# A change to a kernel

A Trainium2 kernel in raw Bass for eight cores. Each change is traced through the code before it is run; then its result is given, and at the end why.

## The inputs

From the reference program:

~~~python
D_MODEL = 1024
BATCH = 32
SEQ = 2048
DEPTH = 1
GRID_W = 64
CTX_LEN = 256
D_FF = 2816
D_CONV = 1024
CONV_WIDTH = 31
GLA_HEADS = 4
GLA_DK = 128
GLA_DV = 256
GLA_LOWRANK = 16
GLA_TAU = 16.0
GLA_CHUNK = 64
N_MOD = 9
EPS = 1e-6
QK_W = GLA_HEADS * GLA_DK
V_W = GLA_HEADS * GLA_DV
IN_SPLITS = (2 * D_CONV, QK_W, QK_W, V_W, V_W, GLA_LOWRANK, GLA_LOWRANK, D_MODEL, D_MODEL)
D_IN = 2 * D_CONV + 2 * QK_W + 2 * V_W + 2 * GLA_LOWRANK + 2 * D_MODEL
kernel_name = 'hybrid_conv_gla_macaron_dit_layer'
def setup_inputs(seed: int = 0) -> dict:
    key = jax.random.key(seed)
    ks = jax.random.split(key, 32)
    f32 = jnp.float32
    D, L = D_MODEL, DEPTH
    def nrm(k, shape, scale):
        return jax.random.normal(k, shape, f32) * scale
    def gain(k, shape):
        return 1.0 + 0.05 * jax.random.normal(k, shape, f32)
    return {
        'x': nrm(ks[0], (BATCH, SEQ, D), 1.0),
        'c': nrm(ks[1], (BATCH, D), 1.0),
        'ctx': nrm(ks[2], (BATCH, CTX_LEN, D), 1.0),
        'c_ctx': nrm(ks[3], (D,), 1.0),
        'w_mod': nrm(ks[4], (L, D, N_MOD * D), 0.5 * D ** -0.5),
        'b_mod': nrm(ks[5], (L, N_MOD * D), 0.01),
        'g_ffn1': gain(ks[6], (L, D)),
        'w1_gu': nrm(ks[7], (L, D, 2 * D_FF), D ** -0.5),
        'w1_down': nrm(ks[8], (L, D_FF, D), D_FF ** -0.5),
        'g_mix': gain(ks[9], (L, D)),
        'w_in': nrm(ks[10], (L, D, D_IN), D ** -0.5),
        'dw_weight': nrm(ks[11], (L, CONV_WIDTH, D_CONV), CONV_WIDTH ** -0.5),
        'dw_bias': nrm(ks[12], (L, D_CONV), 0.01),
        'conv_ln_g': gain(ks[13], (L, D_CONV)),
        'conv_ln_b': nrm(ks[14], (L, D_CONV), 0.01),
        'w_conv_out': nrm(ks[15], (L, D_CONV, D), D_CONV ** -0.5),
        'w_alpha_f': nrm(ks[16], (L, GLA_LOWRANK, QK_W), GLA_LOWRANK ** -0.5),
        'b_alpha_f': nrm(ks[17], (L, QK_W), 0.1),
        'w_alpha_b': nrm(ks[18], (L, GLA_LOWRANK, QK_W), GLA_LOWRANK ** -0.5),
        'b_alpha_b': nrm(ks[19], (L, QK_W), 0.1),
        'gla_norm_g': gain(ks[20], (L, V_W)),
        'w_gla_out': nrm(ks[21], (L, V_W, D), V_W ** -0.5),
        'w_out': nrm(ks[22], (L, D, D), D ** -0.5),
        'g_ffn2': gain(ks[23], (L, D)),
        'w2_gu': nrm(ks[24], (L, D, 2 * D_FF), D ** -0.5),
        'w2_down': nrm(ks[25], (L, D_FF, D), D_FF ** -0.5),
        'g_final': gain(ks[26], (D,)),
    }
~~~

## The kernel

This version passes the check below. Parts that the changes do not touch are left out, as marked.

~~~python
import numpy as np
from contextlib import ExitStack
from collections import deque
import concourse.bass as bass
import concourse.mybir as mybir
from concourse.bass_utils import run_bass_kernel_spmd
F32 = mybir.dt.float32
BF16 = mybir.dt.bfloat16
AF = mybir.ActivationFunctionType
ALU = mybir.AluOpType
ENGS = ("pe", "act", "dve", "pool", "sp")
NDMASEM = {"pe": 1, "act": 8, "dve": 1, "pool": 8, "sp": 24}
# ... lines 13 to 21 left out
NG = 84
TBL_SILU, TBL_EXP, TBL_LNEXP = 1, 2, 4
FUNC_SETS = {AF.Silu: TBL_SILU, AF.Tanh: TBL_SILU | TBL_EXP, AF.Exp: TBL_EXP | TBL_LNEXP, AF.Ln: TBL_LNEXP}
ANY_SET = TBL_SILU | TBL_EXP | TBL_LNEXP
class T:
    __slots__ = ("w", "r", "psum")
    def __init__(self, psum=False):
        self.w = None
        self.r = []
        self.psum = psum
class Op:
    __slots__ = ("eng", "fn", "idx", "waits", "inc", "dma", "sem", "semval", "vc", "cnt", "fin")
# ... lines 34 to 37 left out
        self.dma = dma
# ... lines 39 to 44 left out
        self.fin = 0.0
class Prog:
# ... lines 47 to 52 left out
    def add(self, eng, fn, reads=(), writes=(), dma=False):
# ... lines 54 to 88 left out
        for key, (val, o) in best.items():
            if clk.get(key, -1) >= val:
                continue
            op.waits.append(o)
# ... lines 93 to 112 left out
    def emit_one(self, e, eng, sems, dsems):
# ... lines 114 to 116 left out
        for o in self.ops[e]:
# ... lines 118 to 133 left out
            if ins is None:
# ... lines 135 to 137 left out
            elif o.inc:
                ins.then_inc(sems[e], 1)
def squeeze_ops(ops):
# ... lines 141 to 146 left out
    return [o for _, o in best.values()]
class Buf:
# ... lines 149 to 161 left out
    def take(self):
# ... lines 163 to 168 left out
        for _ in range(self.nts):
            t = T(self.psum)
            t.r = list(ops)
            self.ts.append(t)
    def drop(self):
        ops = list(self.hist)
        for t in self.ts:
            if t.w is not None:
                ops.append(t.w)
# ... lines 178 to 183 left out
class Pool:
    def __init__(self, name, bufs):
        self.name = name
        self.fr = deque(bufs)
        self.n = len(bufs)
        self.bufs = list(bufs)
    def take(self, n):
        got = [b for b in self.fr if b.free()][:n]
        if len(got) < n:
            return None
        for b in got:
            self.fr.remove(b)
            b.take()
        return got
    def rel(self, b):
        b.drop()
        self.fr.append(b)
# ... lines 201 to 210 left out
class Merge:
    BIAS = {(e, n): b for e, b in (("act", 1.5), ("dve", 0.7)) for n in (5, 6, 7)}
    LAT = {"pe": 0.25, "act": 0.2, "dve": 0.15, "pool": 0.2, "sp": 0.1}
    def __init__(self, P):
        self.P = P
        self.run_ = []
        self.blk = []
        self.flags = set()
# ... lines 219 to 225 stand in the diff
        self.new = []
        self.log = []
    def spawn(self, gen, pp=0, po=2):
        self.seq += 1
        self.new.append(Task(gen, pp, po, self.seq))
    def flag(self, *k):
        self.flags.add(k)
    def step(self, t, val):
# ... lines 234 to 237 left out
        while True:
            if x[0] == "op":
# ... lines 240 to 242 left out
                for _, rd, wr in x[3]:
                    for tl in rd:
                        o = tl.w
                        if o is not None:
                            f = o.fin + (0.1 if o.eng != eng or o.dma else 0.0)
                            if f > r:
                                r = f
                        if tl.psum:
                            for o in tl.r:
                                if o.eng != eng and o.fin > r:
                                    r = o.fin
                    for tl in wr:
                        o = tl.w
                        if o is not None and (o.eng != eng or o.dma) and o.fin + 0.1 > r:
                            r = o.fin + 0.1
                        for o in tl.r:
                            if (o.eng != eng or o.dma) and o.fin + 0.1 > r:
                                r = o.fin + 0.1
                t.ready = r
                self.run_.append(t)
# ... lines 263 to 265 left out
            if got is None:
                self.blk.append(t)
# ... lines 268 to 272 left out
    def attempt(self, x):
# ... lines 274 to 276 left out
        if got is None:
            return None
        return got[0] if x[2] == 1 else got
    def settle(self):
        while True:
# ... lines 282 to 287 left out
            if self.blk:
                old, self.blk = self.blk, []
                old.sort(key=lambda t: (t.po, t.seq))
                for t in old:
                    got = self.attempt(t.want)
                    if got is None:
                        self.blk.append(t)
# ... lines 295 to 299 left out
    def go(self):
        P = self.P
        self.settle()
        while self.run_:
            best = None
            bk = None
            for t in self.run_:
# ... lines 307 to 314 left out
                if bk is None or k < bk:
# ... lines 316 to 320 left out
            e, dur, items, nb, sets = x[1], x[2], x[3], x[4], x[5]
# ... lines 322 to 328 left out
            if nb is not None:
                (fn, rd, wr) = items[0]
                op = P.add(e, fn, rd, wr, dma=True)
                self.free[e] = s + dur
                if e == "pool":
                    self.cast_free = max(s + 1.2, self.cast_free) + nb / 220e3
# ... lines 335 to 343 stand in the diff
                fin = end + self.LAT[e]
                for (fn, rd, wr) in items:
                    op = P.add(e, fn, rd, wr)
                    op.fin = fin
            self.step(best, None)
            self.settle()
        if self.blk:
            raise RuntimeError("stuck: " + "; ".join(str(t.want[1] if t.want[0] == "wait" else t.want[1].name) for t in self.blk[:12]))
def op(eng, dur, items, sets=0):
    return ("op", eng, dur, items, None, sets)
def build(nseq, NT, NCX):
    assert NT % 512 == 0 and NCX % 128 == 0 and NCX <= 512
    NTT = NT // 512
    NXB = NT // 128
    NCB = NCX // 128
    TOK = NT + NCX
    NCOL = nseq + 1
# ... lines 361 to 367 left out
    cT_d = dram_in("cT", [128, 8, NCOL])
# ... lines 369 to 385 left out
    M = Merge(P)
    es = ExitStack()
    with es:
# ... lines 389 to 399 left out
        def sb(name, shape, dt):
            off = cur[0]
            cur[0] += nbytes(shape, dt)
            assert cur[0] <= SB_END, f"SBUF overflow at {name}: {cur[0]}"
            return at(name, shape, dt, off)
        allbufs = []
        def mkbuf(name, views, off, nts=1):
            h = {}
            size = 0
            for k, (shape, dt, o) in views.items():
                h[k] = at(f"{name}_{k}", shape, dt, off + o)
                size = max(size, o + nbytes(shape, dt))
            b = Buf(off, size, nts, False, h)
            allbufs.append(b)
            return b
        def mkpool(name, n, views, nts=1, base=None):
            bufs = []
            for i in range(n):
                off = cur[0] if base is None else base[0]
                b = mkbuf(f"{name}{i}", views, off, nts)
                if base is None:
                    cur[0] += b.size
                    assert cur[0] <= SB_END, f"SBUF overflow at {name}: {cur[0]}"
                else:
                    base[0] += b.size
                bufs.append(b)
            return Pool(name, bufs)
        cst = sb("cst", [128, 4, 128], F32)
        ident = cst[:, 0, :]
        ident_bf = sb("ident_bf", [128, 128], BF16)
        maskF = sb("maskF", [128, 128], BF16)
        maskB = sb("maskB", [128, 128], BF16)
        smF = sb("smF", [128, 512], BF16)
        ones_bf = sb("ones_bf", [128, 128], BF16)
        kc_ = sb("kconst", [128, 4], F32)
        vecs = sb("vecs", [128, 144], F32)
        dwc = sb("dwc", [128, 8, 32], F32)
        walh = sb("walh", [96, 2, 512], BF16)
# ... lines 438 to 444 stand in the diff
        t_SC = [[T() for _ in range(3)] for _ in range(NCOL)]
        V_GF1, V_GMIX, V_GF2, V_GFIN, V_DWB, V_LNG, V_LNB, V_NBA, V_BMOD = 0, 8, 16, 24, 32, 40, 48, 56, 64
        eps_ap = kc_[:, 0:1]
# ... lines 448 to 453 stand in the diff
        banks = []
        for i in range(8):
            h = es.enter_context(nc.psum_tensor(f"pb{i}", [128, 512], F32))
            banks.append(Buf(i, 1, 1, True, {"f": h}))
        PD = Pool("PD", banks[0:4])
        PG = Pool("PG", banks[4:7])
        PS = Pool("PS", banks[7:8])
        wide = [Buf(i, 1, 1, True, banks[i].h) for i in range(7)]
        for i in range(7):
            wide[i].over.append(banks[i])
            banks[i].over.append(wide[i])
        PA = Pool("PA", wide)
        NJH = NJ // 2
        WR = mkpool("WR", 7, {"g": ([128, 8, 256], BF16, 0), "d": ([128, NJH, 128], BF16, 0)})
        f512 = {"f": ([128, 512], F32, 0), "b": ([128, 512], BF16, 0)}
        EV = mkpool("EV", 4, f512)
        NM = mkpool("NM", 9, f512)
        arena = cur[0]
        p = [arena]
        HP = mkpool("hF", 1, {"b": ([128, NJ, 512], BF16, 0)}, NJ, p)
        c8 = {"b": ([128, 8, 512], BF16, 0)}
        moff = arena + 6 * 2048 + 2 * max(TOK, 2304) + 2048 + 4096
        p[0] = max(p[0], moff)
        moff = p[0]
        OP_ = mkpool("OG", 1, c8, 8, p)
        p[0] += 16384
        UP = mkpool("uF", 2, c8, 8, p)
        XP = mkpool("X", 2, {"f": ([128, 8, 512], F32, 0)}, 8, p)
        end_ac = p[0]
# ... lines 483 to 493 stand in the diff
        UCP = mkpool("uC", 1, {"b": ([128, 8, NCX], BF16, 0)}, 8, p)
        assert p[0] <= moff + 3 * 8192
        p = [arena]
        QKP = mkpool("QK", 6, {"q": ([128, 512], BF16, 0), "k": ([128, 512], BF16, 1024)}, 2, p)
        HL = mkpool("HL", 1, {"b": ([96, max(TOK, 2304)], BF16, 0)}, NTT + 1, p)
        KT = mkpool("KT", 2, {"b": ([128, 4, 128], BF16, 0)}, 1, p)
        RP = mkpool("R", 4, {"f": ([128, 256], F32, 0)}, 1, p)
        ZR = mkpool("ZR", 3, {"b": ([128, 512], BF16, 0)}, 1, p)
        ZS = mkpool("ZS", 2, {"b": ([128, 4, 544], BF16, 0)}, 4, p)
        CO = mkpool("CO", 2, {"b": ([128, 512], BF16, 0)}, 1, p)
        WD = mkpool("WD", 2, {"b": ([128, 4, 8, 32], BF16, 0)}, 1, p)
        VP = mkpool("V", 8, {"v": ([128, 4, 256], BF16, 0)}, 2, p)
        dv = {"q": ([128, 512], BF16, 0), "k": ([128, 512], BF16, 1024), "s": ([128, 4, 256], BF16, 2048)}
        DB = mkpool("DB", 5, dv, 6, p)
        DF = mkpool("DF", 2, dv, 6, p)
        SS = mkpool("SS", 2, {"f": ([128, 16], F32, 0)}, 3, p)
        MK = mkpool("MK", 3, {"b": ([128, 4, 128], BF16, 0)}, 1, p)
        ON = mkpool("ON", 1, {"b": ([128, 4, 256], BF16, 0)}, 4, p)
        GO = mkpool("GO", 2, {"b": ([128, 2, 512], BF16, 0)}, 1, p)
        end_b = p[0]
        cur[0] = max(end_ac, end_b + 8192)
        build.report = dict(arena=arena, ac=end_ac - arena, b=end_b - arena, top=cur[0], limit=SB_END)
        assert cur[0] <= SB_END, f"SBUF overflow: {build.report}"
        for i, a in enumerate(allbufs):
            for b in allbufs[i + 1:]:
                if a.off < b.off + b.size and b.off < a.off + a.size:
                    a.over.append(b)
                    b.over.append(a)
        sems = {e: es.enter_context(nc.semaphore(f"s_{e}")) for e in ENGS}
        dsems = {e: [es.enter_context(nc.semaphore(f"d_{e}{i}")) for i in range(NDMASEM[e])] for e in ENGS}
        def dma(q, nb, out, in_, reads=(), writes=(), **kw):
            return ("op", q, 0.1 if q != "pool" else 1.0,
                    [(lambda e: e.dma_start(out=out, in_=in_, **kw), reads, writes)], nb, 0)
        def mmi(out, lhsT, rhs, start, stop, reads, writes):
            return (lambda e: e.matmul(out, lhsT, rhs, start=start, stop=stop), reads, writes)
        def tri(out, in_, idn, reads, writes):
            return (lambda e: e.transpose(out, in_, idn), reads, writes)
        def act(out, in_, func, reads, writes, bias=None, scale=None, n=512, accum=None):
            kw = {}
            na = 0
            if bias is not None:
                kw["bias"] = bias
                na += 1
            if scale is not None:
                kw["scale"] = scale
                if not isinstance(scale, float):
                    na += 1
            if accum is not None:
                kw["accum_out"] = accum
                na += 1
            return op("act", 0.15 + n * 0.000834 + 0.1 * na,
                      [(lambda e: e.activation(out, in_, func, **kw), reads, writes)], FUNC_SETS.get(func, 0))
        def vdur(n, rate=1.0):
            return (n / rate + 150) / 960.0
        def tt(out, in0, in1, o, reads, writes, n=512, rate=1.0, eng="dve"):
            d = vdur(n, rate) if eng == "dve" else 0.1 + n * 0.0027
            return op(eng, d, [(lambda e: e.tensor_tensor(out, in0, in1, o), reads, writes)])
        def stt(out, in0, scalar, in1, op0, op1, reads, writes, n=512):
            return op("dve", vdur(n) + 0.06, [(lambda e: e.scalar_tensor_tensor(out=out, in0=in0, scalar=scalar, in1=in1, op0=op0, op1=op1),
                                               reads, writes)])
        def vcopy(out, in_, reads, writes, n=512, rate=1.0, eng="dve"):
            d = vdur(n, rate) if eng == "dve" else 0.15 + n * 0.0011
# ... lines 556 to 558 left out
        def wait(*k):
            return ("wait", k)
        MMU = 0.2158
        def mdur(n, w):
            return n * max(w / 2400.0 + 0.0025, 0.05)
        t_wg = [T() for _ in range(NG)]
        t_wdn = [T() for _ in range(16)]
        t_wm = [T() for _ in range(18)]
        t_et = [[[T() for _ in range(NTT + 1)] for _ in range(2)] for _ in range(2)]
        t_z = [[T() for _ in range(NTT)] for _ in range(8)]
        t_zpad = T()
        t_cvs = [[T() for _ in range(8)] for _ in range(NTT)]
        t_ogs = [[T() for _ in range(NH)] for _ in range(NTT)]
        t_x1 = [[T() for _ in range(4)] for _ in range(NTT)]
        t_out = []
        def ref_g(i):
            return ("g", i)
        def ref_d(i):
            return ("d", i)
# ... lines 578 to 591 stand in the diff
            wcnt[0] += 1
            yield wait("w", n)
            b, r = wq.pop(n)
# ... lines 595 to 611 stand in the diff
            sq = None
            for c in range(8):
                if flagk is not None:
                    yield wait(*flagk, c)
                if c == 0:
                    yield act(acc.h["f"][:, :W], src(c), AF.Square, [ts[c]], [acc.t], n=W)
# ... lines 618 to 620 left out
                if sq is not None:
# ... lines 622 to 629 left out
        def rstd_of(sm, W):
            ps = yield acq(PS)
            yield op("pe", mdur(1, W), [mmi(ps.h["f"][:, :W], ones_bf[:], sm.h["b"][:, :W], True, True, [t_c, sm.t], [ps.t])])
            NM.rel(sm)
            rs = yield acq(NM)
            yield act(rs.h["f"][:, :W], ps.h["f"][:, :W], AF.Ln, [ps.t, t_c], [rs.t], bias=eps_ap, n=W)
# ... lines 636 to 638 left out
        def modulate(dst, tdst, src, ts, rs, W, A, Bv, tsc):
            prev = None
            for c in range(8):
                tmp = yield acq(NM)
                yield tt(tmp.h["f"][:, :W], src(c), rs.h["f"][:, :W], ALU.mult, [ts[c], rs.t], [tmp.t], n=W)
                if prev is not None:
                    pc, pt = prev
                    yield act(dst(pc), pt.h["f"][:, :W], AF.Identity, [pt.t, tsc], [tdst(pc)], bias=Bv[:, pc:pc + 1], scale=A[:, pc:pc + 1], n=W)
                    NM.rel(pt)
                prev = (c, tmp)
            pc, pt = prev
            yield act(dst(pc), pt.h["f"][:, :W], AF.Identity, [pt.t, tsc], [tdst(pc)], bias=Bv[:, pc:pc + 1], scale=A[:, pc:pc + 1], n=W)
            NM.rel(pt)
            NM.rel(rs)
        info = {}
        def ainfo(s, ti):
            isx = ti < NTT
            return isx, (512 if isx else NCX), (s if isx else nseq), (ti * 512 if isx else NT)
        def load_x(s, ti, X, q="sp"):
            isx, W, col, tok0 = ainfo(s, ti)
            xf = X.h["f"]
            if isx:
                for c in range(0, 8, 2):
                    yield dma("sp", 524288, xf[:, c:c + 2, :], x_d[s, ti, :, c:c + 2, :], writes=X.ts[c:c + 2])
            else:
                yield dma("sp", 4096 * W, xf[:, :, :W], ctx_d[s], writes=X.ts)
        def late_x(s, ti):
            X = yield acq(XP)
            yield from load_x(s, ti, X)
            info[("A", s, ti)][0] = X
            M.flag("X", "A", s, ti)
# ... lines 670 to 679 stand in the diff
            sm = yield from norm_sum(lambda c: xf[:, c, :W], X.ts, W)
            rs = yield from rstd_of(sm, W)
            if s == 0:
                yield wait("sc", 0)
            u = yield acq(UP if isx else UCP)
            uf = u.h["b"]
            info[("A", s, ti)] = [X, u]
            yield from modulate(lambda c: uf[:, c, :W], lambda c: u.ts[c], lambda c: xf[:, c, :W], X.ts, rs, W,
                                SC[:, col, 0, :], SC[:, col, 1, :], t_SC[col][0])
            M.flag("u", "A", s, ti)
            if late:
                UTX.rel(X)
                u2_free()
                M.spawn(late_x(s, ti), 0, 6)
            else:
# ... lines 695 to 701 stand in the diff
                t.r = t.r + ops
            M.flag("u2free")
        def post_a(s, ti):
            isx, W, col, tok0 = ainfo(s, ti)
            X, u = info.pop(("A", s, ti))
            xf = X.h["f"]
            sm = yield from norm_sum(lambda c: xf[:, c, :W], X.ts, W, ("res", "A", s, ti))
            if isx:
                for c in range(0, 8, 2):
                    yield dma("sp", 524288, x1_s[ti, :, c:c + 2, :], xf[:, c:c + 2, :], reads=X.ts[c:c + 2], writes=[t_x1[ti][c // 2]])
            rs = yield from rstd_of(sm, W)
            if s == 0:
                yield wait("sc", 1)
                yield wait("u2free")
            yield from modulate(lambda c: U2T[:, c, tok0:tok0 + W], lambda c: t_U2[ti], lambda c: xf[:, c, :W], X.ts, rs, W,
                                SC[:, col, 3, :], SC[:, col, 4, :], t_SC[col][1])
            (XP if isx else XCP).rel(X)
            M.flag("u2", s, ti)
        def ev_gu(hb, j, pa, W, key):
            sa = yield acq(EV)
            yield act(sa.h["f"][:, :W], pa.h["f"][:, :W], AF.Silu, [pa.t], [sa.t], n=W)
# ... lines 723 to 725 left out
            yield tt(hb.h["b"][:, j, :W], sa.h["f"][:, :W], pb.h["f"][:, :W], ALU.mult, [sa.t, pb.t], [hb.ts[j]], n=W)
            PA.rel(pb)
            EV.rel(sa)
            M.flag(*key, "h", j)
        def ev_dn(X, o, pd, W, G, tsc, key):
            xf = X.h["f"]
            yield stt(xf[:, o, :W], pd.h["f"][:, :W], G[:, o:o + 1], xf[:, o, :W], ALU.mult, ALU.add, [pd.t, tsc, X.ts[o]], [X.ts[o]], n=W)
            PA.rel(pd)
            M.flag("res", *key, o)
        def refs_ffn(which):
            return [ref_g((G_GU1, G_GU2)[which] + j) for j in range(NJ)] + [ref_d(2 * (which * 8 + o) + e) for o in range(8) for e in range(2)]
        def ffn(mem, which, after=None):
            for (key, W, col, hb, up) in mem:
                yield wait("u", *key)
            for j in range(NJ):
                wb = yield from wnext(ref_g((G_GU1, G_GU2)[which] + j))
                wt = wb.h["g"]
                for (key, W, col, hb, up) in mem:
# ... lines 744 to 746 left out
                    yield op("pe", mdur(8, W), [mmi(pa.h["f"][:, :W], wt[:, kc, 0:128], uf[:, kc, :W], kc == 0, kc == 7, [wb.t, u.ts[kc]], [pa.t]) for kc in range(8)])
                    M.spawn(ev_gu(hb, j, pa, W, key), 1, 0)
                    pb = yield acq(PA)
                    yield op("pe", mdur(8, W), [mmi(pb.h["f"][:, :W], wt[:, kc, 128:256], uf[:, kc, :W], kc == 0, kc == 7, [wb.t, u.ts[kc]], [pb.t]) for kc in range(8)])
                    info[(key, "pb", j)] = pb
                    M.flag(*key, "pb", j)
# ... lines 753 to 757 left out
            st = {}
            def dn(n, j0, j1):
                o, (key, W, col, hb, up) = units[n]
                wb, pd = st[n]
                return op("pe", mdur(j1 - j0, W), [mmi(pd.h["f"][:, :W], wb[j // NJH].h["d"][:, j % NJH, :], hb.h["b"][:, j, :W], j == 0, j == NJ - 1, [wb[j // NJH].t, hb.ts[j]], [pd.t])
                                                   for j in range(j0, j1)])
            def get(n):
                if n % nm == 0:
                    k2 = 2 * (which * 8 + units[n][0])
                    w0 = yield from wnext(ref_d(k2))
                    w1 = yield from wnext(ref_d(k2 + 1))
                    wb = (w0, w1)
                else:
                    wb = st[n - 1][0]
                pd = yield acq(PA)
                st[n] = (wb, pd)
            def done(n):
                o, (key, W, col, hb, up) = units[n]
                wb, pd = st[n]
# ... lines 777 to 798 left out
        def u2r(kc, t0, W):
            return U2T[:, kc, t0:t0 + W]
        def a_groups(s):
            xs = list(range(NTT - 1, -1, -1))
            if s == 0:
                g = [xs[:2]] + [[t] for t in xs[2:]]
                if len(g) > 1:
                    g[-1].append(NTT)
                else:
                    g.append([NTT])
                return g
            return [[NTT, xs[0]]] + [[t] for t in xs[1:]]
        late_tile = (0, NTT - 3) if NTT > 3 else None
        def phase_a(s):
            hb = yield acq(HP)
            gr = a_groups(s)
            for n, g in enumerate(gr):
                if n + 1 < len(gr):
                    for ti in gr[n + 1]:
# ... lines 818 to 821 left out
                for n2, ti in enumerate(g):
                    isx, W, col, tok0 = ainfo(s, ti)
                    if not isx:
                        yield wait("u", "A", s, ti)
                        hp = HCP
                        hc = yield acq(hp)
                    elif n2 == 1 and g[0] < NTT:
                        hp = HP2
                        hc = yield acq(hp)
                    mem.append((("A", s, ti), W, col, hb if isx and hp is not HP2 else hc, UP if isx else UCP))
# ... lines 832 to 843 stand in the diff
        border = [NTT] + list(range(NTT - 1, -1, -1))
        def ev_lr(ps, hl, s, ti, t0, W):
            hv = hl.h["b"]
            yield act(hv[0:96, t0:t0 + W], ps.h["f"][0:96, :W], AF.Copy, [ps.t], [hl.ts[ti]], n=W)
            yield tt(hv[64:96, t0:t0 + W], ps.h["f"][64:96, :W], hv[64:96, t0:t0 + W], ALU.subtract, [ps.t, hl.ts[ti]], [hl.ts[ti]], n=W)
            PD.rel(ps)
            M.flag("lr", s, ti)
        def ev_q(ps, sl, W):
            yield act(sl.h["q"][:, :W], ps.h["f"][:, :W], AF.Copy, [ps.t], [sl.ts[0]], scale=float(128 ** -0.5), n=W)
            PD.rel(ps)
        def ev_k(ps, sl, W, fl):
            yield vcopy(sl.h["k"][:, :W], ps.h["f"][:, :W], [ps.t], [sl.ts[1]], n=W)
            PD.rel(ps)
            M.flag(*fl)
        def ev_v(ps, vl, half, n, fl):
            yield act(vl.h["v"][:, 2 * half:2 * half + n, :], ps.h["f"][:, :n * 256].rearrange("p (a c) -> p a c", c=256), AF.Copy, [ps.t], [vl.ts[half]], n=n * 256)
            PD.rel(ps)
            M.flag(*fl)
        def ev_og(s, i, ps, ob, c):
# ... lines 863 to 865 left out
            yield stt(t2.h["b"][:], t1.h["f"][:], 1.0, ps.h["f"][:], ALU.add, ALU.mult, [t1.t, ps.t], [t2.t])
# ... lines 867 to 869 left out
            yield tt(ob.h["b"][:, c, :], ob.h["b"][:, c, :], t2.h["b"][:], ALU.mult, [ob.ts[c], t2.t], [ob.ts[c]], rate=2.0)
            EV.rel(t2)
            M.flag("ogx", s, i, c)
        def ev_glu(s, blk, i, pa, pb):
# ... lines 874 to 877 left out
            yield stt(z.h["b"][:], th.h["f"][:], 1.0, pa.h["f"][:], ALU.add, ALU.mult, [th.t, pa.t], [z.t])
            PD.rel(pa)
            EV.rel(th)
            yield dma("sp", 131072, z_s[blk * 128:(blk + 1) * 128, 15 + i * 512:15 + (i + 1) * 512], z.h["b"][:], reads=[z.t], writes=[t_z[blk][i]])
            ZR.rel(z)
            M.flag("z", s, blk, i)
        def zsrc(blk, i, k):
            return bass.AP(tensor=z_s.tensor, offset=(blk * 128) * ZP + i * 512 + k, ap=[[ZP, 32], [32 * ZP, 4], [1, 540]])
        def conv_task(s, blk):
            wd = yield acq(WD)
            wv = wd.h["b"]
            yield tt(wv[:].rearrange("p j m c -> p (j m) c"), dwc[:, blk, :].unsqueeze(2).to_broadcast([128, 32, 32]),
                     delta.unsqueeze(1).to_broadcast([128, 32, 32]), ALU.mult, [t_c], [wd.t], n=1024)
            for i in range(NTT):
                for i2 in range(max(0, i - 1), min(NTT, i + 2)):
                    yield wait("z", s, blk, i2)
                zs = yield acq(ZS)
                rd = [t_z[blk][i2] for i2 in range(max(0, i - 1), min(NTT, i + 2))] + [t_zpad]
                for k in range(4):
                    yield dma("sp", 138240, zs.h["b"][32 * k:32 * k + 32, :, 0:540], zsrc(blk, i, k), reads=rd, writes=[zs.ts[k]])
# ... lines 898 to 900 left out
                for m in range(8):
                    for j in range(4):
                        items.append(mmi(pv[32 * j:32 * j + 32, :], wv[:, j, m, :], zs.h["b"][:, j, 4 * m:4 * m + 512], m == 0, m == 7,
# ... lines 904 to 908 left out
        def ev_conv(s, blk, i, ps):
            co = yield acq(CO)
            yield act(co.h["b"][:], ps.h["f"][:], AF.Identity, [ps.t, t_c], [co.t], bias=vecs[:, V_DWB + blk:V_DWB + blk + 1])
            PD.rel(ps)
            yield dma("sp", 131072, cv_s[i, :, blk, :], co.h["b"][:], reads=[co.t], writes=[t_cvs[i][blk]])
            CO.rel(co)
            M.flag("cv", s, i, blk)
        def gates(s, h, d, hl):
            order = border if d == 1 else [NTT] + list(range(NTT))
# ... lines 918 to 922 left out
            for ti in order:
                isx, W, _, t0 = ainfo(s, ti)
                nb = W // 128
# ... lines 926 to 930 left out
                M.flag("slot", s, h, d, ti)
                ps = yield acq(PG)
                yield op("pe", mdur(1, W), [mmi(ps.h["f"][:, :W], walh[:, d, h * 128:(h + 1) * 128], hl.h["b"][0:96, t0:t0 + W], True, True, [t_c, hl.ts[ti]], [ps.t])])
# ... lines 934 to 936 left out
                yield act(gv, ps.h["f"][:, :W], AF.Exp, [ps.t, t_c], [g.t], bias=nb_col, scale=-1.0, n=W)
                PG.rel(ps)
                yield act(gv, gv, AF.Ln, [g.t, t_c], [g.t], bias=one_ap, n=W)
                yield op("dve", (2 * W + 150) / 960.0, [(lambda e, a=rv(gv), b=smF[:, 0:W]: e.tensor_tensor_scan(out=a, data0=b, data1=a, initial=0.0, op0=ALU.mult, op1=ALU.add),
                                                        [g.t, t_c], [g.t])])
                last = 127 if d == 0 else 0
                ecols = et[:, (ti * 4 if isx else NXB):(ti * 4 if isx else NXB) + nb]
                tet = t_et[h % 2][d][ti]
                yield act(ecols, gv.rearrange("p (b t) -> p b t", t=128)[:, :, last], AF.Exp, [g.t], [tet], scale=-1.0 / 16, n=nb)
                if isx:
                    e1 = yield acq(NM)
                    yield act(e1.h["f"][:, :W], gv, AF.Exp, [g.t], [e1.t], scale=-1.0 / 16, n=W)
                    yield tt(sl.h["q"][:, :W], qs.h["q"][:, :W], e1.h["f"][:, :W], ALU.mult, [qs.ts[0], e1.t], [sl.ts[0]], n=W, eng="pool")
                    NM.rel(e1)
                yield act(gv, gv, AF.Exp, [g.t], [g.t], scale=1.0 / 16, n=W)
                yield tt(sl.h["k"][:, :W], qs.h["k"][:, :W], gv, ALU.mult, [qs.ts[1], g.t], [sl.ts[1]], n=W)
# ... lines 953 to 968 left out
        def states(s, h, d):
            order = border if d == 1 else [NTT] + list(range(NTT))
# ... lines 971 to 983 left out
            for ti in order:
                isx, W, _, t0 = ainfo(s, ti)
                nb = W // 128
# ... lines 987 to 1002 left out
                for pi in range(0, nb, 2):
                    pair = cs[pi:pi + 2]
# ... lines 1005 to 1036 left out
        def outs(s, h):
            for i in range(NTT):
# ... lines 1039 to 1057 left out
                A = mk[0]
# ... lines 1059 to 1104 left out
        def phase_b(s):
            hl = yield acq(HL)
            hlc[0] = hl
            for h in range(NH):
                wqk = yield from wnext(ref_g(G_QK + h))
                wv_ = yield from wnext(ref_g(G_V + h))
                for ti in border:
                    isx, W, _, t0 = ainfo(s, ti)
# ... lines 1113 to 1126 left out
                    nb = W // 128
# ... lines 1128 to 1265 left out
        def merge(s, i):
            M.spawn(load_x1(s, i), 0, 3)
            if i == 0:
                for i2 in range(NTT):
                    for blk in range(8):
                        yield wait("cv", s, i2, blk)
# ... lines 1272 to 1287 left out
            for o in range(8):
# ... lines 1289 to 1293 left out
                yield op("pe", mdur(8, 512), [mmi(pgb.h["f"][:], wg.h["g"][:, kc, 128:256], u2r(kc, t0, 512), kc == 0, kc == 7, [wg.t, t_U2[i]], [pgb.t]) for kc in range(8)])
                info[("mgb", s, i, o)] = pgb
                M.flag("mgb", s, i, o)
# ... lines 1297 to 1302 left out
                yield op("pe", mdur(8, 512), [mmi(pyc.h["f"][:], wy.h["g"][:, kc, 0:128], cv.h["b"][:, kc, :], kc == 0, kc == 7, [wy.t, cv.ts[kc]], [pyc.t]) for kc in range(8)])
                info[("myc", s, i, o)] = pyc
                M.flag("myc", s, i, o)
# ... lines 1306 to 1309 left out
                yield op("pe", mdur(8, 512), [mmi(pyg.h["f"][:], wy.h["g"][:, kc, 128:256], ob.h["b"][:, kc, :], kc == 0, kc == 7, [wy.t, ob.ts[kc]], [pyg.t]) for kc in range(8)])
                info[("myg", s, i, o)] = pyg
                M.flag("myg", s, i, o)
# ... lines 1313 to 1326 left out
            def wo(o, wb, ps, k0, k1):
                c0 = (o % 2) * 128
                return op("pe", mdur(k1 - k0, 512), [mmi(ps.h["f"][:], wb.h["g"][:, kc, c0:c0 + 128], mt.h["b"][:, kc, :], kc == 0, kc == 7, [wb.t, mt.ts[kc]], [ps.t])
                                                     for kc in range(k0, k1)])
# ... lines 1331 to 1349 left out
        def prep_f2(s, i, X):
# ... lines 1351 to 1357 left out
            M.flag("X", "F", *key[1:])
            yield from modulate(lambda c: uf[:, c, :], lambda c: u.ts[c], lambda c: xf[:, c, :], X.ts, rs, 512,
                                SC[:, s, 6, :], SC[:, s, 7, :], t_SC[s][2])
            M.flag("u", "F", s, i)
        def fin(s, i):
# ... lines 1363 to 1367 left out
            for c in range(8):
                yield stt(xf[:, c, :], xf[:, c, :], vecs[:, V_GFIN + c:V_GFIN + c + 1], rs.h["f"][:], ALU.mult, ALU.mult, [X.ts[c], t_c, rs.t], [X.ts[c]])
                if c % 2 == 1:
                    to = T()
                    yield dma("sp", 524288, out_d[s, i, :, c - 1:c + 1, :], xf[:, c - 1:c + 1, :], reads=X.ts[c - 1:c + 1], writes=[to])
                    t_out.append(to)
            NM.rel(rs)
            XP.rel(X)
        def f2(s, i):
# ... lines 1377 to 1380 left out
            M.spawn(fin(s, i), 0, 7)
# ... lines 1382 to 1386 left out
        def phase_c(s):
            M.flag("bdone", s)
            yield from merge(s, 0)
            for i in range(NTT):
                if i + 1 < NTT:
                    yield from merge(s, i + 1)
                if i == NTT - 1 and s + 1 < nseq:
                    for ti in a_groups(s + 1)[0]:
                        M.spawn(prep_a(s + 1, ti), 0, 3)
                yield from f2(s, i)
        def refs_c(s):
            r = refs_m()
            for i in range(NTT):
                if i + 1 < NTT:
                    r += refs_m()
                r += refs_ffn(1)
# ... lines 1403 to 1424 stand in the diff
                kind = n % 3
                bm = vecs[:, V_BMOD + ch * 4:V_BMOD + ch * 4 + 4]
                gv = (V_GF1, V_GMIX, V_GF2)[n // 3]
                slot = {0: 1, 1: 0, 2: 2}[kind] + 3 * (n // 3)
                for col in range(NCOL):
                    dst = SC[:, col, slot, half * 4:half * 4 + 4]
                    src = pt.h["f"][:, 0:4 * NCOL].rearrange("p (j c) -> p j c", c=NCOL)[:, :, col]
                    tsc = t_SC[col][n // 3]
                    yield tt(dst, src, bm, ALU.add, [pt.t, t_c], [tsc], n=4)
                    if kind == 1:
                        yield stt(dst, dst, 1.0, vecs[:, gv + half * 4:gv + half * 4 + 4], ALU.add, ALU.mult, [tsc, t_c], [tsc], n=4)
                    elif kind == 2:
                        yield op("dve", 0.2, [(lambda e, dst=dst: e.tensor_scalar(dst, dst, 0.5, None, ALU.mult), [tsc], [tsc])])
                PS.rel(pt)
                if ch in (5, 11, 17):
# ... lines 1440 to 1453 stand in the diff
            yield v(lambda e: e.memset(kc_[:, 0:1], EPS), [], [t_c])
            yield v(lambda e: e.memset(kc_[:, 1:2], 1.0), [], [t_c])
            yield v(lambda e: e.memset(kc_[:, 2:3], 256 * EPS), [], [t_c])
            yield v(lambda e: e.memset(smF[:], 1.0), [], [t_c])
            yield v(lambda e: e.memset(smF[:].rearrange("p (a c) -> p a c", c=128)[:, :, 0:1], 0.0), [t_c], [t_c])
            yield v(lambda e: e.tensor_copy(ident_bf[:], ident), [t_c], [t_c])
            yield v(lambda e: e.tensor_copy(maskF[:], cst[:, 1, :]), [t_c], [t_c])
# ... lines 1461 to 1467 stand in the diff
                yield tt(walh[32:64, d, :], w[32:64, :], walh[32:64, d, :], ALU.subtract, [wl[d].t, t_c], [t_c])
            for b in wl:
                NM.rel(b)
            zt = yield acq(NM)
            yield v(lambda e: e.memset(zt.h["b"][:], 0.0), [], [zt.t])
            zv = z_s.rearrange("(a p) t -> p a t", p=128)
            yield dma("sp", 32768, zv[:, :, 0:15], zt.h["b"][:, 0:120].rearrange("p (a t) -> p a t", t=15), reads=[zt.t], writes=[t_zpad])
            yield dma("sp", 32768, zv[:, :, NT + 15:NT + 31], zt.h["b"][:, 0:128].rearrange("p (a t) -> p a t", t=16), reads=[zt.t], writes=[t_zpad])
# ... lines 1476 to 1482 stand in the diff
        def dense():
# ... lines 1484 to 1491 stand in the diff
                yield from phase_b(s)
                yield from phase_c(s)
        all_refs = []
        for s in range(nseq):
# ... lines 1496 to 1505 stand in the diff
        build.est = (dict(M.free), M.loads, {e: len(P.ops[e]) for e in ENGS})
        with nc.Block() as block:
            def run_eng(ename):
                def f(eng):
                    P.emit_one(ename, eng, sems, dsems)
# ... lines 1511 to 1515 left out
            block.sync(run_eng("sp"))
    return nc, P
def _pp(v):
    return np.ascontiguousarray(np.asarray(v, np.float32).reshape(-1, 128).T)
def _tile(w, c0, n=128):
    return w[:, c0:c0 + n].reshape(8, 128, n).transpose(1, 0, 2)
def make_in_maps(inp, nseq, ncores):
    f = lambda k: np.asarray(inp[k], np.float32)
    x, c, ctx = f("x"), f("c"), f("ctx")
    B, NT, _ = x.shape
    NCX = ctx.shape[1]
    NTT = NT // 512
# ... lines 1528 to 1537 left out
    wal[:, 0:16, 0] = f("w_alpha_f").reshape(16, 512)
    wal[:, 16:32, 1] = f("w_alpha_b").reshape(16, 512)
    wal = wal.reshape(96, 2, 512)
    a = np.arange(128)
    cst = np.zeros((128, 4, 128), np.float32)
    cst[:, 0, :] = np.eye(128, dtype=np.float32)
# ... lines 1544 to 1549 stand in the diff
    for i, k in ((G_GU1, "w1_gu"), (G_GU2, "w2_gu")):
        w = f(k)[0]
        for j in range(NJ):
            wg[i + j, :, :, 0:128] = _tile(w, j * 128)
            wg[i + j, :, :, 128:256] = _tile(w, DFF + j * 128)
    for h in range(4):
# ... lines 1556 to 1570 left out
    for i, k in enumerate(("w1_down", "w2_down")):
# ... lines 1572 to 1574 left out
    wm = np.ascontiguousarray(f("w_mod")[0].reshape(8, 128, 18, 512).transpose(2, 1, 0, 3))
    gnb = np.ascontiguousarray(np.broadcast_to(f("gla_norm_g").reshape(1, 1024), (128, 1024)))
    shared = {"vecs": vecs, "dwc": dwc, "walpha": wal, "gn": gnb, "consts": cst, "wa": np.ascontiguousarray(wa), "w_mod": wm,
              "wg": wg.reshape(NG, 128, 2048), "wdn": wdn.reshape(16, 128, NJ * 128)}
    maps = []
    for i in range(ncores):
# ... lines 1581 to 1583 left out
        m["cT"] = np.ascontiguousarray(cv.T.reshape(8, 128, nseq + 1).transpose(1, 0, 2))
        m["x"] = np.ascontiguousarray(x[sl].reshape(nseq, NTT, 512, 8, 128).transpose(0, 1, 4, 3, 2))
        m["ctx"] = np.ascontiguousarray(ctx[sl].reshape(nseq, NCX, 8, 128).transpose(0, 3, 2, 1))
        maps.append(m)
    return maps
def kernel(**inputs):
    x = inputs["x"]
    B, NT, _ = x.shape
    NCX = inputs["ctx"].shape[1]
    nseq = B // NCORES
    nc, _ = build(nseq, NT, NCX)
    maps = make_in_maps(inputs, nseq, NCORES)
    res = run_bass_kernel_spmd(nc, maps, core_ids=list(range(NCORES)))
    NTT = NT // 512
    out = np.empty((B, NT, D), np.float32)
    for i, r in enumerate(res.results):
# ... lines 1600 to 1602 left out
~~~

## The check

Each version is built for the chip and then run in the instruction-level simulator with its race detector on. The run must end, and the outputs must be finite and agree with the reference within bounds. A version can fail by a data race, a semaphore race, a deadlock, NaN or inf, wrong values, a read of memory that it has not written, or a refusal by the build. The simulator fills memory that was never written with NaN and refuses most reads of bytes that still belong to an earlier tile. The race detector takes semaphore waits and drains, with what follows from them, as order. Queue order serves between TensorE's matmuls and transposes, except in the row-tile case below; on another engine it does not order a compute instruction's write after an earlier compute instruction's read, whatever the distance. It also counts as data races, when nothing orders them, two engines on one PSUM bank and 32-partition quadrant, reads included; two matmuls from different row tiles of one tiling mode into one bank and quadrant; and two Pool instructions in which different Q7 cores both read or both write the same 16 partitions, the cores being counted from each operand's start partition. A wait on an engine's compute instruction covers its earlier compute instructions. Most reads of SBUF or PSUM bytes last written under another tensor's name are refused, padding included.

## Change 1, to the kernel above

~~~diff
--- before.py
+++ after.py
@@ -219,7 +219,7 @@
         self.free = {e: 0.0 for e in ENGS}
         self.dma_free = 0.0
         self.cast_free = 0.0
-        self.rate = 190e3
+        self.rate = 260e3
         self.tbl = 0
         self.seq = 0
         self.loads = 0
@@ -335,9 +335,9 @@
                     op.fin = self.cast_free + 1.5
                 else:
                     st = max(s + 1.2, self.dma_free)
-                    busy = min(max(self.cast_free - st, 0.0), nb / 110e3)
-                    self.dma_free = st + busy + max(nb - busy * 110e3, 0.0) / self.rate
-                    op.fin = self.dma_free + 0.9
+                    busy = min(max(self.cast_free - st, 0.0), nb / 150e3)
+                    self.dma_free = st + busy + max(nb - busy * 150e3, 0.0) / self.rate
+                    op.fin = self.dma_free + 1.4
             else:
                 end = s + dur
                 self.free[e] = end
@@ -438,7 +438,7 @@
         gn = sb("gn", [128, 1024], F32)
         WA = sb("wa", [128, 8, 96], BF16)
         SC = sb("SC", [128, NCOL, 9, 8], F32)
-        scT = sb("scT", [128, 8, NCOL], F32)
+        scT = sb("scT", [128, 8, 32], F32)
         ET = [[sb(f"ET{i}_{d}", [128, NXB + NCB], F32) for d in range(2)] for i in range(2)]
         t_c = T()
         t_scT = T()
@@ -448,6 +448,7 @@
         one_ap = kc_[:, 1:2]
         eps256_ap = kc_[:, 2:3]
         delta = cst[:, 3, 0:32]
+        sel = cst[:, 3, 32:32 + NCOL]
         u2off = cur[0]
         U2T = sb("U2T", [128, 8, TOK], BF16)
         t_U2 = [T() for _ in range(NTT + 1)]
@@ -483,11 +484,10 @@
         MP = mkpool("MT", 1, c8, 8, [arena])
         CP = mkpool("CV", 1, c8, 8, [moff + 8192])
         CPS = [mkpool("CVa", 1, c8, 8, [SB_END - SB_END % 64 - 8192]), mkpool("CVb", 1, c8, 8, [arena + 8192])] + [CP] * NTT
-        WMP = mkpool("WM", 2, {"f": ([128, 8, 512], F32, 0)}, 1, [arena])
+        WMP = Pool("WM", mkpool("WM", 2, {"f": ([128, 8, 512], F32, 0)}, 1, [arena]).bufs + mkpool("WM2", 2, {"f": ([128, 8, 512], F32, 0)}, 1, [u2off]).bufs)
         WMU = mkpool("WU", 2, {"f": ([128, 8, 512], F32, 0)}, 1, [u2off])
         UTX = mkpool("UX", 1, {"f": ([128, 8, 512], F32, 0)}, 8, [u2off])
         HP2 = mkpool("hG", 1, {"b": ([128, NJ, 512], BF16, 0)}, NJ, [moff])
-        WMP2 = mkpool("WN", 1, {"f": ([128, 8, 512], F32, 0)}, 1, [moff])
         p = [moff]
         HCP = mkpool("hC", 1, {"b": ([128, NJ, NCX], BF16, 0)}, NJ, p)
         XCP = mkpool("XC", 1, {"f": ([128, 8, NCX], F32, 0)}, 8, p)
@@ -578,14 +578,18 @@
         plan = []
         wq = {}
         wcnt = [0]
+        ticks = {}
         def loader(refs):
             for n, (k, i) in enumerate(refs):
                 b = yield acq(WR)
+                yield wait("cast", k, i if k == "g" else i // 2)
                 if k == "g":
                     yield dma("sp", 524288, b.h["g"][:], wg_s[i].rearrange("p (k c) -> p k c", c=256), reads=[t_wg[i]], writes=[b.t])
                 else:
                     yield dma("sp", 360448, b.h["d"][:], wdn_s[i // 2].rearrange("p (k c) -> p k c", c=128)[:, (i % 2) * NJH:(i % 2 + 1) * NJH, :], reads=[t_wdn[i // 2]], writes=[b.t])
                 wq[n] = (b, (k, i))
+                ticks[n] = T()
+                ticks[n].w = b.t.w
                 M.flag("w", n)
         def wnext(ref):
             n = wcnt[0]
@@ -595,17 +599,25 @@
             assert r == ref, (r, ref)
             return b
         def caster(order):
-            for n, (k, i) in enumerate(order):
+            for n, (k, i, first) in enumerate(order):
+                if first < 38:
+                    lead = 4
+                elif first < len(refs_a(0)) + 44:
+                    lead = 42
+                else:
+                    lead = 62
                 rd = [t_wm[3]] if n == 0 else []
+                if first >= lead:
+                    yield wait("w", first - lead)
+                    rd.append(ticks[first - lead])
                 if n >= 2:
-                    k6, i6 = order[n - 2]
-                    rd = [(t_wg if k6 == "g" else t_wdn)[i6]]
+                    k2, i2, _ = order[n - 2]
+                    rd.append((t_wg if k2 == "g" else t_wdn)[i2])
                 if k == "g":
                     yield dma("pool", 1572864, wg_s[i].rearrange("p (a c) -> p a c", c=1024), wg_d[i].rearrange("p (a c) -> p a c", c=1024), reads=rd, writes=[t_wg[i]])
                 else:
                     yield dma("pool", 2162688, wdn_s[i].rearrange("p (a c) -> p a c", c=1408), wdn_d[i].rearrange("p (a c) -> p a c", c=1408), reads=rd, writes=[t_wdn[i]])
-                if n % 4 == 3:
-                    M.flag("cast", n)
+                M.flag("cast", k, i)
         def norm_sum(src, ts, W, flagk=None):
             acc = yield acq(NM)
             out = None
@@ -670,10 +682,8 @@
         def prep_a(s, ti):
             isx, W, col, tok0 = ainfo(s, ti)
             late = (s, ti) == late_tile
-            if s == 0 and not isx:
+            if late:
                 yield wait("sc", 2)
-            if late:
-                yield wait("sc", 1)
             X = yield acq(UTX if late else XP if isx else XCP)
             xf = X.h["f"]
             yield from load_x(s, ti, X)
@@ -695,7 +705,7 @@
                 M.flag("X", "A", s, ti)
         def u2_free():
             ops = []
-            for b in WMU.bufs + UTX.bufs:
+            for b in WMP.bufs[2:] + WMU.bufs + UTX.bufs:
                 ops += b.hist
             ops = squeeze_ops(ops)
             for t in t_U2:
@@ -832,12 +842,11 @@
                 yield from ffn(mem, 0)
                 if hc is not None:
                     hp.rel(hc)
-                if s == 0 and n == 0:
-                    M.flag("pair")
-                    if late_tile is None:
-                        u2_free()
+                if s == 0 and n == 0 and late_tile is None:
+                    yield wait("sc", 2)
+                    u2_free()
                 for ti in g:
-                    M.spawn(post_a(s, ti), 0, 5)
+                    M.spawn(post_a(s, ti), 0, 1 if n + 1 == len(gr) else 5)
             HP.rel(hb)
         def refs_a(s):
             return refs_ffn(0) * len(a_groups(s))
@@ -1403,22 +1412,22 @@
             return r
         mt_psum = {}
         def mod_task(chs, part):
-            wpool = (WMP, WMU, WMP2)[part]
-            if part == 2:
-                yield wait("pair")
+            wpool = (WMP, WMU)[part]
             for ch in chs:
                 if part == 1:
-                    yield wait("A", 0, a_groups(0)[0][0], "h", 1 + 3 * (ch - 6))
+                    yield wait("A", 0, a_groups(0)[0][0], "h", 1 + (ch - 6) * 20 // 11)
                 wm = yield acq(wpool)
                 yield dma("sp", 2097152, wm.h["f"][:], wmod_d[ch], reads=[], writes=[wm.t, t_wm[ch]])
+                yield wait("scT")
                 pr = yield acq(PD)
-                yield op("pe", 8 * 4 * MMU, [mmi(pr.h["f"][0:NCOL, :], scT[:, kc, :], wm.h["f"][:, kc, :], kc == 0, kc == 7, [wm.t, t_scT], [pr.t]) for kc in range(8)])
+                yield op("pe", 2 * 4 * MMU * 1.15, [mmi(pr.h["f"][32 * j:32 * j + 32, :], scT[:, 2 * j + e, :], wm.h["f"][:, 2 * j + e, :], e == 0, e == 1, [wm.t, t_scT], [pr.t])
+                                                    for e in range(2) for j in range(4)])
                 wpool.rel(wm)
                 row = yield acq(EV)
-                yield act(row.h["f"][0:NCOL, :], pr.h["f"][0:NCOL, :], AF.Copy, [pr.t], [row.t])
+                yield act(row.h["f"][:], pr.h["f"][:], AF.Copy, [pr.t], [row.t])
                 PD.rel(pr)
                 pt = yield acq(PS)
-                yield op("pe", 0.5, [tri(pt.h["f"][:, sub * NCOL:(sub + 1) * NCOL], row.h["f"][0:NCOL, sub * 128:(sub + 1) * 128], ident[0:NCOL, 0:NCOL], [row.t, t_c], [pt.t])
+                yield op("pe", 0.8, [mmi(pt.h["f"][:, sub * NCOL:(sub + 1) * NCOL], row.h["f"][:, sub * 128:(sub + 1) * 128], sel, True, True, [row.t, t_c], [pt.t])
                                      for sub in range(4)])
                 EV.rel(row)
                 n, half = ch // 2, ch % 2
@@ -1440,14 +1449,17 @@
                     M.flag("sc", ch // 6)
         def init():
             yield dma("sp", 327680, cst[:], cst_d, writes=[t_c])
+            M.spawn(mod_task(range(0, 6), 0), 0, 0)
+            yield op("dve", 0.2, [(lambda e: e.memset(scT[:], 0.0), [], [t_scT])])
+            yield dma("sp", 4096, scT[:, :, 0:NCOL], cT_d, writes=[t_scT])
             for dst, src in ((vecs[:], vecs_d), (dwc[:], dwc_d), (gn[:], gn_d)):
                 yield dma("sp", 65536, dst, src, writes=[t_c])
-            yield dma("sp", 4096, scT[:], cT_d, writes=[t_scT])
             wl = yield acq(NM, 2)
             yield dma("sp", 4096, wl[0].h["f"][0:96, :], wal_d[:, 0, :], writes=[wl[0].t])
             yield dma("sp", 4096, wl[1].h["f"][0:96, :], wal_d[:, 1, :], writes=[wl[1].t])
             yield dma("pool", 65536, WA[:], wa_d, writes=[t_c])
-            yield op("act", 0.3, [(lambda e: e.activation(scT[:], scT[:], AF.Silu), [t_scT], [t_scT])], TBL_SILU)
+            yield op("act", 0.3, [(lambda e: e.activation(scT[:, :, 0:NCOL], scT[:, :, 0:NCOL], AF.Silu), [t_scT], [t_scT])], TBL_SILU)
+            M.flag("scT")
             def v(fn, rd, wr, dur=0.2):
                 return op("dve", dur, [(fn, rd, wr)])
             yield v(lambda e: e.memset(ones_bf[:], 1.0 / D), [], [t_c])
@@ -1461,7 +1473,7 @@
             yield v(lambda e: e.tensor_copy(maskB[:], cst[:, 2, :]), [t_c], [t_c])
             yield v(lambda e: e.tensor_scalar(gn[:], gn[:], 8.0, None, ALU.mult), [t_c], [t_c])
             yield v(lambda e: e.tensor_scalar(vecs[:, V_NBA:V_NBA + 8], vecs[:, V_NBA:V_NBA + 8], -1.0, None, ALU.mult), [t_c], [t_c])
-            yield v(lambda e: e.tensor_scalar(cst[:, 3, :], cst[:, 3, :], 0.5, None, ALU.mult), [t_c], [t_c])
+            yield v(lambda e: e.tensor_scalar(cst[:, 3, 0:32], cst[:, 3, 0:32], 0.5, None, ALU.mult), [t_c], [t_c])
             for d in range(2):
                 w = wl[d].h["f"]
                 yield v(lambda e, d=d, w=w: e.tensor_copy(walh[:, d, :], w[0:96, :]), [wl[d].t], [t_c], 0.4)
@@ -1476,7 +1488,6 @@
             NM.rel(zt)
             for ti in a_groups(0)[0]:
                 M.spawn(prep_a(0, ti), 0, 1)
-            M.spawn(mod_task(range(0, 6), 0), 0, 1)
             M.spawn(caster(cast_order), 0, 9)
             M.spawn(dense(), 5, 0)
             M.spawn(loader(all_refs), 0, 0)
@@ -1484,8 +1495,7 @@
             for s in range(nseq):
                 if s == 0:
                     yield wait("sc", 0)
-                    M.spawn(mod_task(range(6, 12), 1), 3, 4)
-                    M.spawn(mod_task(range(12, 18), 2), 3, 4)
+                    M.spawn(mod_task(range(6, 18), 1), 3, 4)
                 yield from phase_a(s)
                 M.spawn(prep_c(s, 0), 0, 5)
                 M.spawn(prep_c(s, 1), 0, 6)
@@ -1496,10 +1506,11 @@
             all_refs += refs_a(s) + refs_b(s) + refs_c(s)
         cast_order = []
         seen = set()
-        for r in [(k, i // 2 if k == "d" else i) for k, i in all_refs]:
+        for n, (k, i) in enumerate(all_refs):
+            r = (k, i // 2 if k == "d" else i)
             if r not in seen:
                 seen.add(r)
-                cast_order.append(r)
+                cast_order.append(r + (n,))
         M.spawn(init(), 0, 0)
         M.go()
         P.add("sp", lambda e: None, reads=t_out)
@@ -1544,6 +1555,7 @@
     cst[:, 1, :] = (a[:, None] <= a[None, :])
     cst[:, 2, :] = (a[:, None] >= a[None, :])
     cst[:, 3, 0:32] = (a[:, None] % 32 == a[None, 0:32])
+    cst[:, 3, 32:64] = cst[:, 3, 0:32]
     win = f("w_in")[0]
     wa = np.concatenate([_tile(win, 5120, 32)] * 3, axis=2)
     wg = np.empty((NG, 128, 8, 256), np.float32)
~~~

### Trace

1. Hunks in order.
 - `self.rate`, the `150e3` and `op.fin` constants alter only the time estimates that choose issue order.
 - `scT` grows from `[128, 8, NCOL]` to `[128, 8, 32]` F32.
 - `sel = cst[:, 3, 32:32 + NCOL]` is new.
 - `WMP` becomes four 16 KiB buffers, two at `arena` and two at `u2off`; `WMP2` goes.
 - `loader` waits on `("cast", k, i)` and records `ticks`; `caster` waits on `("w", first - lead)`.
 - `prep_a`: the late tile waits for `("sc", 2)`, the context tile no longer does. `u2_free` covers `WMP.bufs[2:]`.
 - `phase_a`: the `pair` flag goes; the last group's `post_a` gets `po` 1.
 - `mod_task`: matmuls on four column tiles, then a matmul with `sel` in place of the transpose.
 - `init`: earlier spawn, memset of `scT`, flag `scT`, scaling limited to `cst[:, 3, 0:32]`.
 - `dense`, `cast_order` and the host `cst` follow.

2. Time constants. `P.add` takes dependences from the `T` objects in issue order. A wait therefore points only to an operation already added, and a different order cannot by itself make an engine cycle. It can only change which task holds which buffer.

3. Space. Growth is 8·(32−5)·4 = 864 bytes. The sum, unpadded:
 - constants `cst` to `walh` 7760; `gn` 4096, `WA` 1536, `SC` 1440, `scT` 1024, `ET` 288, giving 16144;
 - `U2T` 36864, `WR` 28672, `EV` 8192, `NM` 18432: the arena starts at 108304;
 - A/C: 23040 + 8192 + 16384 + 16384 + 32768 = 96768;
 - B: `QK` 12288, `HL` 4608, `KT` 2048, `R` 4096, `ZR` 3072, `ZS` 8704, `CO` 2048, `WD` 4096, `V` 16384, `DB` 20480, `DF` 8192, `SS` 128, `MK` 3072, `ON` 2048, `GO` 4096 = 95360, plus 8192 = 103552.

 The top is 211856. The Trainium skill gives about 208 KiB usable, so roughly 1,000 bytes remain before padding. Rounding sizes to 64 would add about 300. `SB_END` and the base of `cur` are left out, so this closes only against the skill's figure, with a small doubt kept.

4. Overlap of the new `WM2`. Two buffers take 32768 bytes from `u2off`; `U2T` is 8·2304·2 = 36864, so they stay inside. They overlap `WMU` and `UTX`, and the `allbufs` loop links these through `over`. `U2T` itself is no `Buf`. Its writers are `post_a`, which for `s == 0` does `yield wait("u2free")`; `u2_free` adds the history of `WMP.bufs[2:] + WMU.bufs + UTX.bufs` to every `t_U2`. The line covers the new buffers.

5. Removal of `WMP2` at `moff`. The context tile's old wait on `("sc", 2)` kept it behind `WMP2`. Does `XCP` now meet anything at `moff`? The `WM` pair at `arena` reaches arena+32768, past `moff`, but part 0 finishes before `yield wait("sc", 0)` lets `phase_a` start. `HP2` (22528 bytes at `moff`) is released by `hp.rel(hc)` after group 0, and the context prep belongs to group 2, spawned in trip n = 1. Overlaps also block `take` through `over`. Closed.

6. Progress of the modulation chain. NTT = 4: groups are [3, 2], [1], [0, 4]; the late tile is 1. Part 1 waits on `"h", 1 + (ch - 6) * 20 // 11`: ch 6 gives 1, ch 11 gives 10, ch 17 gives 21. NJ = 22, so 21 exists. These flags come from tile 3's `ev_gu` in group 0, which needs only `sc` 0. Could dense starve `PD`, since `PA` shares its banks? Dense stops at `wait("u", *key)` for tile 1, the banks drain, and the chunks finish; `sc` 2 is flagged. Then the late prep takes `UTX`, modulates, and calls `u2_free`. Tiles 3 and 2 in `post_a` each hold one `NM` buffer (`rs`) and one `XP`; seven `NM` remain and the late prep needs about three. After `u2free` both `XP` buffers come back, for `late_x` and for tile 0. No cycle.

7. `caster` and `loader`. First trips: firsts 0 to 3 need no wait. First 4 waits for `("w", 0)`, whose load needs only the cast of ref 0. A middle trip: `("d", 0)` has first 22 and waits for load 18, which needs `WR` buffers consumed by dense, which needs only earlier refs. At 114 (38·3) the first `G_QK` uses lead 42 and waits for load 72, a repeat of an already cast weight. Items with first 158 or more use 62. The wait always points to a smaller index, and all items up to it are cast earlier. The keys match: loader uses `i // 2` for `d`, caster flags an already halved `i`. `ticks[n].w = b.t.w` is set after the load was added and before `M.flag("w", n)`. The read of `wg_s` now certainly finds `t_wg[i].w` set. `t_wm[3]` may still have no writer at n = 0, but that read only delays the cast; no bytes depend on it.

8. `scT` contents. `memset(scT[:], 0.0)` writes `t_scT`, the DMA into columns 0:5 writes it after, and the Silu works on columns 0:5 in place. `M.flag("scT")` follows, and the matmul is behind `yield wait("scT")` with `t_scT` among its reads. All 32 columns are written under that name, so no NaN enters; Silu leaves the zero columns alone.

9. The column-tile matmuls. `lhsT` is [128, 32], `rhs` [128, 512], output partitions 32j to 32j+31. K is 128, so all use one row tile; the Trainium skill's PSUM page lets different column tiles write one bank on different partitions. Order is e = 0 for j 0..3, then e = 1. Does j = 1's `start` clear j = 0's partial sum? The PSUM page limits the clear to the bank times the quadrants written, so each `start` touches its own quadrant. Chunks 2j+e cover 0 to 7 once. The kernel's convolution already places outputs at `pv[32 * j:32 * j + 32, :]` through the same helper. All 128 partitions of `pr` are written before the full ACT copy to `row`.

10. The `sel` matmul. Output [128, 5] = `row` slice transposed times `sel`, where `sel[p, c]` is 1 when p % 32 = c. It sums the four partial rows p = c + 32j, exactly the K split. The four `sub` groups share a bank, each a single start-and-stop matmul on its own columns; clearing bits leaves data intact. Both operands are F32 in SBUF. Host columns 32:64 copy 0:32, and the scaling by 0.5 now stops at 32, so `sel` stays 1 and `delta` is still halved.

11. Early spawn against `t_c`. `mod_task` now runs while `init` still writes under `t_c`. What it reads is `sel` and two ranges of `vecs` (`V_BMOD` and gains). Their DMAs are issued before the flag `scT`. Each later write under `t_c` follows the earlier one through the tracker or in its own engine's order (the body of `add` is left out), so a wait on the last writer covers them. Later init writes alter `vecs[:, 56:64]` and `cst[:, 3, 0:32]`, neither of which it reads.

12. In the printed lines, `po` 1 for the last `post_a` only alters the sort in `settle`; buffers are as many as before.

13. No fault found. The riskiest new access is the use of `U2T` space by `WM2`, closed by `for b in WMP.bufs[2:] + WMU.bufs + UTX.bufs`. The leftover doubt is the SBUF total of step 3 and hidden limits on fp32 column tiles. The forecast is a pass.

Verdict before the run: it passes the check (chance of passing: 85 in 100).

### Result

The version passed the check. It also gave the right result on a Trainium2 chip.

## Why change 1 passed

A near version read memory that it had not written, or went out of bounds:

~~~text
RuntimeError: Attempt to read data for sbuf tensor scT_56 (id: 19) accessed memory that's uninitialized
~~~

From that version to this one:

~~~diff
--- before.py
+++ after.py
@@ -1419,4 +1419,5 @@
                 wm = yield acq(wpool)
                 yield dma("sp", 2097152, wm.h["f"][:], wmod_d[ch], reads=[], writes=[wm.t, t_wm[ch]])
+                yield wait("scT")
                 pr = yield acq(PD)
                 yield op("pe", 2 * 4 * MMU * 1.15, [mmi(pr.h["f"][32 * j:32 * j + 32, :], scT[:, 2 * j + e, :], wm.h["f"][:, 2 * j + e, :], e == 0, e == 1, [wm.t, t_scT], [pr.t])
@@ -1450,8 +1451,8 @@
             yield dma("sp", 327680, cst[:], cst_d, writes=[t_c])
             M.spawn(mod_task(range(0, 6), 0), 0, 0)
+            yield op("dve", 0.2, [(lambda e: e.memset(scT[:], 0.0), [], [t_scT])])
+            yield dma("sp", 4096, scT[:, :, 0:NCOL], cT_d, writes=[t_scT])
             for dst, src in ((vecs[:], vecs_d), (dwc[:], dwc_d), (gn[:], gn_d)):
                 yield dma("sp", 65536, dst, src, writes=[t_c])
-            yield op("dve", 0.2, [(lambda e: e.memset(scT[:], 0.0), [], [t_scT])])
-            yield dma("sp", 4096, scT[:, :, 0:NCOL], cT_d, writes=[t_scT])
             wl = yield acq(NM, 2)
             yield dma("sp", 4096, wl[0].h["f"][0:96, :], wal_d[:, 0, :], writes=[wl[0].t])
@@ -1459,4 +1460,5 @@
             yield dma("pool", 65536, WA[:], wa_d, writes=[t_c])
             yield op("act", 0.3, [(lambda e: e.activation(scT[:, :, 0:NCOL], scT[:, :, 0:NCOL], AF.Silu), [t_scT], [t_scT])], TBL_SILU)
+            M.flag("scT")
             def v(fn, rd, wr, dur=0.2):
                 return op("dve", dur, [(fn, rd, wr)])
~~~

The most fragile point is the early `M.spawn(mod_task(range(0, 6), 0), 0, 0)`. It runs beside `init`, which still has to write `scT`. The code decides the rule: `P.add` builds its waits from the `T` records present when an operation is added. A matmul added before the memset therefore gets no wait on it.

`yield wait("scT")` before the matmul, paired with `M.flag("scT")` after the Silu, puts the memset, the DMA and the Silu on `t_scT` first.

The near version had neither line. Its memset also stood after the `vecs`, `dwc` and `gn` DMAs. Its message says that the read of `scT` met uninitialized memory, so a read went ahead of the memset. The reader is likely the column-tile matmul, since the message names only the tensor. A likely cause is that those three DMAs all write `t_c` and, in the time estimates, queue one after another behind the 2 MiB weight load.

Moving the memset and the DMA up alone would probably end the message, but the matmul could still be added before the Silu and read `c` without it; not run. Before the change, `mod_task` was spawned at the end of `init`, after all these writes.

The trace in hindsight. Step 8 decided it: it ties the matmul to `yield wait("scT")` and finds every column written. Step 13 still ranked the `WM2` overlap as riskier.

Step 2 is false: "It can only change which task holds which buffer." Issue order also decides which writers the tracker knows when a read is added, and the near version failed on `scT`, a fixed tensor outside every pool.

Step 12's "only alters the sort in `settle`" rests on left-out lines, because the key in `go` is not printed. Steps 4, 6 and 11 lean on the left-out `add`, buffer history and release lines. Step 3's total of 211856 recounts correctly. The build settles its doubt about space, and the right result on the chip settles the doubt about fp32 column tiles.

To carry over. When a change spawns a task earlier in a builder that derives waits from already added operations, check that every writer of the values it reads, the last in-place update of those columns included, is added before the read, for example by a flag set after that update.
